# A change to a kernel

A Trainium2 kernel in Tile. Each change is traced through the code before it is run; then its result is given, and at the end why.

## The inputs

From the reference program:

~~~python
D_MODEL = 1024
BATCH = 1
SEQ = 2048
DEPTH = 1
DEC_BATCH = 8
DEC_SEQ = 4
PAST_LEN = 4096
PAGE_SIZE = 128
D_MIX = D_MODEL
N_HEADS_ATT = 8
HEAD_DIM = 64
D_ATT = N_HEADS_ATT * HEAD_DIM
N_GROUPS_SGU = 8
SGU_GROUP_DIM = 64
D_SGU = N_GROUPS_SGU * SGU_GROUP_DIM
CHUNK = 128
BRANCHES = ((128, 1), (512, 4), (2048, 16))
WINDOW = max(w for w, _ in BRANCHES)
Q_BLOCK = 128
N_BUCKETS = 32
MAX_DISTANCE = WINDOW
D_FF = -(-8 * D_MODEL // (3 * 256)) * 256
D_IN = 3 * D_ATT + 2 * D_SGU
EPS = 1e-6
NEG_INF = -1e30
kernel_name = "hymba_dilated_sgu_decoder_step"
_drawn_inputs = setup_inputs
def setup_inputs(seed: int = 0) -> dict:
    key = jax.random.key(seed)
    ks = jax.random.split(key, 20)
    wb = min(WINDOW, PAST_LEN)
    f32 = jnp.float32
    nrm = lambda k, shape: jax.random.normal(k, shape, dtype=f32)
    return {
        "x_prompt": nrm(ks[0], (BATCH, SEQ, D_MODEL)),
        "x_sample": nrm(ks[1], (DEC_BATCH, DEC_SEQ, D_MODEL)),
        "cache_k_win": nrm(ks[2], (DEPTH, DEC_BATCH, wb, N_HEADS_ATT, HEAD_DIM)),
        "cache_v_win": nrm(ks[3], (DEPTH, DEC_BATCH, wb, N_HEADS_ATT, HEAD_DIM)),
        "norm1_g": 1.0 + 0.02 * nrm(ks[4], (DEPTH, D_MODEL)),
        "w_in": nrm(ks[5], (DEPTH, D_MODEL, D_IN)) * D_MODEL ** -0.5,
        "sgu_ln_g": 1.0 + 0.02 * nrm(ks[6], (DEPTH, D_SGU)),
        "sgu_ln_b": 0.02 * nrm(ks[7], (DEPTH, D_SGU)),
        "sgu_w": nrm(ks[8], (DEPTH, N_GROUPS_SGU, CHUNK, CHUNK)) * CHUNK ** -0.5,
        "sgu_b": 1.0 + 0.02 * nrm(ks[9], (DEPTH, N_GROUPS_SGU, CHUNK)),
        "w_out": nrm(ks[10], (DEPTH, D_MIX, D_MODEL)) * D_MIX ** -0.5,
        "norm2_g": 1.0 + 0.02 * nrm(ks[11], (DEPTH, D_MODEL)),
        "w_gate": nrm(ks[12], (DEPTH, D_MODEL, D_FF)) * D_MODEL ** -0.5,
        "w_up": nrm(ks[13], (DEPTH, D_MODEL, D_FF)) * D_MODEL ** -0.5,
        "w_down": nrm(ks[14], (DEPTH, D_FF, D_MODEL)) * D_FF ** -0.5,
        "rel_bias": 0.5 * nrm(ks[15], (N_BUCKETS, N_HEADS_ATT)),
        "final_g": 1.0 + 0.02 * nrm(ks[16], (D_MODEL,)),
    }
def setup_inputs(seed=0):
    import zlib
    import numpy as np
    out = dict(_drawn_inputs(seed))
    spreads = {}
    factors = {'norm1_g': 2.871,
     'sgu_ln_g': 2.743,
     'sgu_ln_b': 2.849,
     'sgu_b': 4.716,
     'norm2_g': 4.571,
     'final_g': 2.854}
    for name, (base, spread) in spreads.items():
        noise = np.random.default_rng([zlib.crc32(name.encode()), seed]).standard_normal(out[name].shape)
        drawn = base * np.exp(spread * noise) if base else spread * noise
        out[name] = jnp.asarray(drawn.astype(out[name].dtype))
    for name, factor in factors.items():
        out[name] = (out[name] * factor).astype(out[name].dtype)
    return out
~~~

## The kernel

This version passes the check below. Parts that the changes do not touch are left out, as marked.

~~~python
import math
from contextlib import ExitStack
import numpy as np
import concourse.bass as bass
import concourse.tile as tile
from concourse import mybir
from concourse._compat import with_exitstack
from concourse.masks import make_identity
F32 = mybir.dt.float32
F32R = mybir.dt.float32r
AF = mybir.ActivationFunctionType
OP = mybir.AluOpType
# ... lines 13 to 16 left out
P = 128
T = 2048
NT = T // P
D = 1024
KD = D // P
H = 8
C = 64
DA = 512
# ... lines 25 to 27 left out
ST = 4
SR = SB * ST
# ... lines 30 to 40 left out
    def at(self, step, phase, fn, *args):
        self.events.append((step, self.PHASES.index(phase), self.n, fn, args))
        self.n += 1
# ... lines 44 to 49 left out
def hymba_step(ctx: ExitStack, tc: tile.TileContext, A: dict, O: dict):
    nc = tc.nc
    sync, act, dve, pool, pe = nc.sync, nc.scalar, nc.vector, nc.gpsimd, nc.tensor
    consts = ctx.enter_context(tc.tile_pool(name="consts", bufs=1))
# ... lines 54 to 56 left out
    turn = [0]
# ... lines 58 to 61 left out
    def ps_t(which=None):
        if which is None:
            which = turn[0]
            turn[0] ^= 1
        return psum.tile([P, 512], F32, name="ps_t%d" % which, tag="t%d" % which, bufs=1)
# ... lines 67 to 80 left out
    ident = consts.tile([P, P], F32, name="ident")
# ... lines 82 to 85 left out
    def small(tag, width, bufs, rows=P):
        return consts.tile([P, width], F32, name=tag, tag=tag, bufs=bufs)[:rows]
    def split_sb(hi, lo, src, eng_hi=None, eng_lo=None):
        if eng_hi is None:
            act.activation(hi, src, AF.Copy)
        else:
            eng_hi.tensor_copy(hi, src)
        (eng_lo or pool).tensor_sub(lo, src, hi.bitcast(F32))
# ... lines 94 to 102 left out
    def rstd_of(r, ss, n, rows, width):
        v = small("rs_v", width, 4, rows) if width == 1 else small("rs_vw", NT, 2, rows)[:, 0:width]
# ... lines 105 to 108 left out
    at = plan.at
# ... lines 110 to 115 left out
    def wide_tile(name):
        return rp.tile([P, 4, 512], F32R, name=name, tag="wide", bufs=2)
# ... lines 118 to 120 left out
    xp = left.enter_context(tc.tile_pool(name="xp", bufs=8))
    wp = left.enter_context(tc.tile_pool(name="wp", bufs=8))
    gate_stack = ExitStack()
    gp = gate_stack.enter_context(tc.tile_pool(name="gp", bufs=1, side="right"))
    sp = left.enter_context(tc.tile_pool(name="sp", bufs=1))
    def big_raw():
        return gp.tile([P, KD, P], F32, name="xr", tag="xr", bufs=2)
    def quad_tile():
        return gp.tile([P, 4, DA], F32, name="un", tag="un", bufs=2)
    xT = {}
    def x_load(t):
        xT[t, "r"] = r = big_raw()
        sync.dma_start(r, A["x_promptT"][:, t * P:(t + 1) * P].rearrange("(k p) t -> p k t", p=P))
    def x_split(t, eng_lo=None):
        xh = xp.tile([P, KD, P], F32R, name="xh", tag="xh")
        xl = xp.tile([P, KD, P], F32R, name="xl", tag="xl")
        split_sb(xh, xl, xT.pop((t, "r")), eng_lo=eng_lo)
        xT[t] = (xh, xl)
    ORDER = ("qkugv", "ugqkv")
    COL = {"q": 0, "k": DA, "v": 2 * DA, "u": 3 * DA, "g": 4 * DA}
    W = {}
    def w_load(n):
        half, ki, k = n // (5 * KD), n // KD % 5, n % KD
        c0 = COL[ORDER[half][ki]]
        W[n, "r"] = r = raw_tile()
        sync.dma_start(r, A["w_in"][k * P:(k + 1) * P, c0:c0 + 512])
    def w_split(n):
        r, k = W.pop((n, "r")), n % KD
        wh = wp.tile([P, 512], F32R, name="wh", tag="wh")
        wl = wp.tile([P, 512], F32R, name="wl", tag="wl")
        act.activation(wh, r, AF.Copy, scale=g1c[:, k:k + 1])
        dve.scalar_tensor_tensor(wl, r, g1c[:, k:k + 1], wh.bitcast(F32), op0=OP.mult, op1=OP.subtract)
        W[n] = (wh, wl)
    ss = gp.tile([P, NT], F32, name="ss")
    xn = {}
    def norm1_load(t):
        xn[t] = quad_tile()[:, 0:2]
        sync.dma_start(xn[t], A["x_prompt"][t * P:(t + 1) * P, :].rearrange("p (a b) -> p a b", a=2))
    def norm1_square(t):
        x = xn.pop(t)
# ... lines 161 to 167 left out
    lng = gp.tile([P, DA], F32, name="lng")
    lnb = gp.tile([P, DA], F32, name="lnb")
# ... lines 170 to 173 left out
    def gate_loads():
        mask["w"] = big_raw()
        sync.dma_start(mask["w"], A["sgu_wT"])
        mask["c"] = big_raw()[:, 0]
        sync.dma_start(mask["c"], A["causal"])
        sync.dma_start(sgb, A["sgu_bT"])
        sync.dma_start(lng, dap(A["sgu_ln_g"], 0, [[0, P], [1, DA]]))
        sync.dma_start(lnb, dap(A["sgu_ln_b"], 0, [[0, P], [1, DA]]))
        dve.memset(wbd, 0.0)
        sync.dma_start(sgbs, dap(A["sgu_bT"], 0, [[0, SB], [H, ST], [1, H]]))
        sync.dma_start(cms, A["causal_s"])
    def gate_diagonal(b):
        sync.dma_start(wbd[b * ST:(b + 1) * ST, :, b * ST:(b + 1) * ST], A["sgu_wT"][0:ST, :, 0:ST])
    def gate_masks():
        dve.tensor_mul(mask["w"], mask["w"], mask["c"].unsqueeze(1).broadcast_to([P, H, P]))
        split_sb(wg_h, wg_l, mask["w"])
        dve.tensor_mul(wbd, wbd, cms.unsqueeze(1).broadcast_to([SR, H, SR]))
    xs = consts.tile([P, KD, 2 * SR], F32R, name="xs", tag="cats").rearrange("p k (a b) -> p k a b", a=2)
    rstds = gp.tile([2 * SR, 2], F32, name="rstds")
    sss = gp.tile([2 * SR, 1], F32, name="sss")
    vns = gp.tile([SR, DA], F32, name="vns")
    def sample_load():
        mask["xn"] = quad_tile()[0:2 * SR, 0:2]
        for a in range(2):
            sync.dma_start(mask["xn"][a * SR:(a + 1) * SR], A["x_sample"].rearrange("p (a b) -> p a b", a=2))
        mask["xr"] = big_raw()[:, 0:2].rearrange("p a (b t) -> p (a b) t", t=SR)
        sync.dma_start(mask["xr"], A["x_sampleT"].rearrange("(k p) t -> p k t", p=P))
    def sample_split():
        act.activation(mask["xn"], mask["xn"], AF.Square, accum_out=sss)
        rstd_of(rstds[:, 0:1], sss, D, 2 * SR, 1)
        dve.tensor_scalar(rstds[:, 1:2], rstds[:, 0:1], 0.125, None, op0=OP.mult)
        act.activation(xs[:, :, 0, :], mask["xr"], AF.Copy)
# ... lines 206 to 213 stand in the diff
                o.append(ps_o())
            outs[half, ki, gi] = o
# ... lines 216 to 221 stand in the diff
            pe.matmul(o[j], xl[:, k, :], wh, start=False, stop=(k == KD - 1))
        if len(GROUPS[gi]) == 2 and half == 0:
            for z, w_ in enumerate((wh, wl)):
                pe.matmul(o[2][0:2 * SR, :], xs[:, k].rearrange("p a b -> p (a b)"), w_, start=(k == 0 and z == 0),
                          stop=(k == KD - 1 and z == 1))
    zn = {}
    def scaled(key, ps, t):
        zn[key, t] = z = zn_tile()
        act.activation(z, ps, AF.Copy, scale=(rstdn if key == "q" else rstd)[:, t:t + 1])
    def transposed(which, key, t):
        z = zn[key, t]
        pt = ps_t(0)
        for j in range(4):
            pe.transpose(pt[:, j * P:(j + 1) * P], z[:, j * P:(j + 1) * P], ident)
        thl = zn[which, t] = pair_tile()
        act.activation(thl[:, 0], pt, AF.Copy)
        dve.tensor_sub(thl[:, 1], pt, thl[:, 0].bitcast(F32))
    def store_transposed(which, t):
        thl = zn.pop((which, t)).rearrange("p z (a t) -> p z a t", a=4)
# ... lines 241 to 244 left out
    def value_split(t):
        z = zn["v", t].rearrange("p (h c) -> p h c", h=H)
        vv = zn["vv", t] = pair_tile().rearrange("p z t -> p (z t)").rearrange("p (h z c) -> p h z c", h=H, z=2)
        split_sb(vv[:, :, 0, :], vv[:, :, 1, :], z, eng_hi=dve)
    def store_values(t):
        sync.dma_start(v_d[t * P:(t + 1) * P], zn.pop(("vv", t)).bitcast(F32))
    def layer_norm_a(src, rows):
        st = small("bn", 6, 2, rows)
        mv = small("mv", 2, 3, rows)
        dve.bn_stats(st, src)
        dve.bn_aggr(mv, st)
        v = small("ln_v", 1, 3, rows)
        r = small("ln_r", 1, 3, rows)
# ... lines 258 to 260 left out
    def layer_norm_b(src, rows, mv, v, r):
        newton(r, v)
        dve.scalar_tensor_tensor(src, src, mv[:, 0:1], lng[:rows], op0=OP.subtract, op1=OP.mult)
        act.activation(src, src, AF.Copy, scale=r)
# ... lines 265 to 267 left out
    def gate_norm_b(t):
        layer_norm_b(zn["g", t], P, *zn.pop(("ln", t)))
    def gate_split(t):
        if t % 4 == 0:
            vn[t // 4] = (wide_tile("vnh"), wide_tile("vnl"))
        vh, vl = vn[t // 4]
        split_sb(vh[:, t % 4], vl[:, t % 4], zn.pop(("g", t)))
    def scaled_u(ps, t):
        if t % 4 == 0:
# ... lines 277 to 283 stand in the diff
            pg = pt[:, e * 256:(e + 1) * 256].rearrange("p (n c) -> p n c", n=4)
            for i, (w_, v_) in enumerate(((wg_h, vh), (wg_h, vl), (wg_l, vh))):
                pe.matmul(pg, w_[:, gg, :], v_[:, :, gg * C:(gg + 1) * C], start=(i == 0), stop=(i == 2))
        for e in range(2):
            gg = g2 * 2 + e
            u = un[g].rearrange("p n (g c) -> p n g c", g=H)[:, :, gg, :]
            dve.scalar_tensor_tensor(u, pt[:, e * 256:(e + 1) * 256].rearrange("p (n c) -> p n c", n=4),
                                     sgb[:, gg:gg + 1], u, op0=OP.add, op1=OP.mult)
    def gated(g, ct):
        zn["so", g, ct] = so = gp.tile([P, 512], F32, name="so", tag="so", bufs=2)
        pt = ps_t(0)
        for n in range(4):
            pe.transpose(pt[:, n * P:(n + 1) * P], un[g][:, n, ct * P:(ct + 1) * P], ident)
        act.activation(so, pt, AF.Copy)
    def store_gated(g, ct):
        sync.dma_start(cat_d[DA + ct * P:DA + (ct + 1) * P, g * 512:(g + 1) * 512], zn.pop(("so", g, ct)))
    def sample_rows(kind, ps):
# ... lines 301 to 306 left out
        act.activation(t_, ps[SR:2 * SR, :], AF.Copy, scale=sc[SR:2 * SR])
# ... lines 308 to 311 left out
    def sample_store(kind):
        z = zn["s", kind]
        sync.dma_start(zs_d["qkv".index(kind)], z)
        if kind != "q":
            sync.dma_start(dap(O[kind + "s"], (WB - ST) * DA, [[WB * DA, SB], [DA, ST], [1, DA]]), z)
# ... lines 317 to 320 left out
    def sample_gate():
        z = zn["s", "g"]
        sync.dma_start(O["sv"], z)
        pg = ps_t(0)
        for gg in range(H):
            cs = slice(gg * C, (gg + 1) * C)
            pe.matmul(pg[0:SR, cs], wbd[:, gg, :], z[:, cs], start=True, stop=True)
        for gg in range(H):
            cs = slice(gg * C, (gg + 1) * C)
            dve.scalar_tensor_tensor(vns[:, cs], pg[0:SR, cs], sgbs[:, gg:gg + 1], vns[:, cs], op0=OP.add, op1=OP.mult)
        sync.dma_start(cs_d[:, DA:D], vns)
    rb = gp.tile([33, H], F32, name="rb")
    bias_s = gp.tile([P, 3, 1, ST * H], F32, name="bias_s")
    tb = {}
    def table_loads():
        dve.memset(rb, 1.0)
        sync.dma_start(rb[0:32, :], A["rel_bias"])
        tb["12"] = big_raw().rearrange("p a b -> p (a b)")
        sync.dma_start(tb["12"][0:33, 0:768], A["oh12"])
        sync.dma_start(tb["12"][0:33, 768:1024], A["oh3"])
    def table(c0, n, dst):
        pt = ps_t(0)
        pe.matmul(pt[0:H, 0:n], rb, tb["12"][0:33, c0:c0 + n], start=True, stop=True)
        l_ = zn_tile()[0:H, 0:n]
        act.activation(l_, pt[0:H, 0:n], AF.Copy, scale=-1.0)
# ... lines 346 to 349 left out
    def sample_table_load():
        tb["s"] = [big_raw().rearrange("p (a b) t -> p a b t", a=2)[0:33] for _ in range(2)]
        for a in range(3):
            sync.dma_start(tb["s"][a // 2][:, a % 2], A["ohs"][:, a * ST:(a + 1) * ST, :])
    def sample_table():
        pt = ps_t(0)
        for a in range(3):
            for t in range(ST):
                i = a * ST + t
                pe.matmul(pt[:, i * H:(i + 1) * H], tb["s"][a // 2][:, a % 2, t, :], rb, start=True, stop=True)
# ... lines 360 to 367 stand in the diff
        if u == 2 and zi == 1:
            x = sp.tile([P, DA], F32, name="kn", tag="kn", bufs=2)
        else:
            x = sp.tile([P, DA], F32, name="kv", tag="kv", bufs=4)
        base = b * WB * DA
        if u == 0:
            n = NFAR + ST
            sync.dma_start(x[0:NFAR], dap(src, base + t * DA, [[16 * DA, NFAR], [1, DA]]))
            act.dma_start(x[NFAR:n], dap(src, base + 1920 * DA, [[DA, ST], [1, DA]]))
        elif u == 1:
            n = NMID
            sync.dma_start(x[0:n], dap(src, base + (1536 + t) * DA, [[4 * DA, n], [1, DA]]))
        else:
            n = P
            sync.dma_start(x[0:P - ST], dap(src, base + 1924 * DA, [[DA, P - ST], [1, DA]]))
# ... lines 383 to 394 stand in the diff
        pr, n = unit.pop(("pr", b, t, u))
# ... lines 396 to 404 stand in the diff
        pt = ps_t(0)
        for u in range(3):
            pe.transpose(pt[:, u * P:(u + 1) * P], S[:, u, bg * 4:bg * 4 + 4, :].rearrange("p b t -> p (b t)"), ident)
        nm = small("nm", 3, 2)
        pp = S[:, :, bg * 4:bg * 4 + 4, :].rearrange("p u b t -> p u (b t)")
        dve.tensor_reduce(nm[:, 0:1], pt[:, 0:3 * P], axis=AX.X, op=OP.max)
        dve.tensor_scalar(nm[:, 1:2], nm[:, 0:1], -1.0, None, op0=OP.mult)
        act.activation(pp, pt[:, 0:3 * P].rearrange("p (u t) -> p u t", u=3), AF.Exp, bias=nm[:, 1:2], accum_out=nm[:, 2:3])
        unit["p", bg] = (pp, nm)
    def softmax_b(bg):
        pp, nm = unit["p", bg]
        dve.reciprocal(nm[:, 2:3], nm[:, 2:3])
        dve.tensor_scalar(pp, pp, nm[:, 2:3], None, op0=OP.mult)
    def softmax_c(bg):
        pp, _ = unit.pop(("p", bg))
        pt = ps_t(0)
        for u in range(3):
            pe.transpose(pt[:, u * P:(u + 1) * P], pp[:, u], ident)
        unit["pT", bg] = pT = sp.tile([P, 3, 4, ST, H], F32, name="pT", tag="pT", bufs=1)
        act.activation(pT.rearrange("p u b t h -> p (u b t h)"), pt[:, 0:3 * P], AF.Copy)
# ... lines 425 to 430 stand in the diff
            dve.tensor_copy(hi, pT[:, u, bi])
            dve.tensor_sub(lo, pT[:, u, bi], hi.bitcast(F32))
    def near_probabilities(b):
        pT = unit["pT", b // 4]
        bi = b % 4
        unit["z1"] = z1 = sp.tile([P, 2, ST * H], F32R, name="z1", tag="z1", bufs=1)
        src = pT[:, 2, bi].rearrange("p t h -> p (t h)")
        dve.tensor_copy(z1[:, 0, :], src)
# ... lines 439 to 446 stand in the diff
        vh, vl, n = unit.pop(("vs", b, i))
# ... lines 448 to 459 stand in the diff
        unit["ao"] = ao = zn_tile()[0:ST]
        act.activation(ao, pa[0:ST, :], AF.Copy)
# ... lines 462 to 492 stand in the diff
    at(32, "misc", gate_loads)
    for b in range(SB):
        at(34 + b, "misc", gate_diagonal, b)
    at(44, "out", gate_masks)
    at(46, "misc", table_loads)
    at(50, "turn", table, 0, 512, l12_d[:, 0:512])
    at(51, "turn", table, 512, 256, l12_d[:, 512:768])
    at(52, "turn", table, 768, 256, l3_d)
    at(55, "misc", table_spread)
    at(55, "misc", sample_table_load)
    at(59, "turn", sample_table)
    for half in range(2):
        for ki, kind in enumerate(ORDER[half]):
# ... lines 506 to 513 stand in the diff
                    t = half * 8 + tj
                    e = e0 + (0 if last else 2 * j)
                    ps = lambda key=key, j=j: outs[key][j]
                    if kind == "u":
                        at(e, "out", lambda ps=ps, t=t: scaled_u(ps(), t))
                        continue
                    at(e, "early" if last else "out", lambda ps=ps, t=t, kind=kind: scaled(kind, ps(), t))
                    if kind in "qk":
                        which = "qk".index(kind)
                        at(e + 1, "turn", transposed, which, kind, t)
                        if kind == "k":
                            at(e + 1, "store", store_rows, kind, t)
                        at(e + 2, "store", store_transposed, which, t)
                    elif kind == "v":
                        at(e + 1, "turn", value_split, t)
                        at(e + 1, "store", store_rows, kind, t)
                        at(e + 2, "store", store_values, t)
                    else:
                        at(e + 1, "turn", gate_norm_a, t)
                        at(e + 2, "turn", gate_norm_b, t)
                        f = e + 4 + (3 if tj in (4, 5) else 0)
                        at(f, "turn", gate_split, t)
# ... lines 536 to 545 stand in the diff
                        at(e0 + 7, "store", sample_store, kind)
                    elif kind == "g":
                        at(e0 + 6, "out", sample_norm_a)
                        at(e0 + 7, "out", sample_norm_b)
                        at(e0 + 9, "turn", sample_gate)
    at(50, "misc", sample_start)
    key_units = [(b, t, u) for b in range(SB) for t in range(ST) for u in range(3)]
    key_steps = [60 + int(i / 1.5) for i in range(18)] + [72 + int(i / 0.85) for i in range(24)] + [101 + int(i / 1.15) for i in range(54)]
    for i, (b, t, u) in enumerate(key_units):
        s0 = key_steps[i]
        if u == 0:
            if t == 0:
# ... lines 558 to 584 stand in the diff
    hev = hev_stack.enter_context(tc.tile_pool(name="hev", bufs=1, side="right", reuse_waits="tile"))
    B0 = 240
    def hsmall(tag, width, bufs, rows=P):
        return hev.tile([P, width], F32, name=tag, tag=tag, bufs=bufs)[:rows]
    heads, loads, sts, fs = {}, {}, {}, {}
    def value_tile(n):
        if n % 3 == 1:
            return hev.tile([P, NT, 2 * C], F32R, name="ve", tag="v", bufs=1)
        return hv.tile([P, NT, 2 * C], F32R, name="v", tag="v", bufs=2)
    def load_head(h):
        d = heads[h] = {}
        rows = slice(h * C, (h + 1) * C)
        qk = hev if h % 2 == 0 else hod
        for nm, w_, parts in (("qh", 0, (0, 0)), ("k", 1, (0, 1)), ("ql", 0, (1, 1))):
            t_ = d[nm] = qk.tile([P, T], F32R, name=nm, tag="qk", bufs=3)
            for s in range(2):
                sync.dma_start(t_[s * C:(s + 1) * C, :].bitcast(F32), qk_d[w_, parts[s], rows, :])
# ... lines 602 to 607 left out
        if h == 0:
            t_ = d["vb"] = value_tile(2 * h + 1)
            for n0, n1 in ((0, 10), (10, NT)):
                sync.dma_start(t_[:, n0:n1].bitcast(F32), dap(v_d, n0 * P * H * 2 * C, [[H * 2 * C, P], [P * H * 2 * C, n1 - n0], [1, 2 * C]]))
                yield
        t_ = d["vp"] = value_tile(2 * h)
        sync.dma_start(t_.bitcast(F32), dap(v_d, h * 2 * C, [[NT * H * 2 * C, P], [H * 2 * C, NT], [1, 2 * C]]))
        yield
        if h > 0:
            t_ = d["vb"] = value_tile(2 * h + 1)
            sync.dma_start(t_.bitcast(F32), dap(v_d, h * 2 * C, [[H * 2 * C, P], [P * H * 2 * C, NT], [1, 2 * C]]))
            yield
    def band_scores(it):
# ... lines 621 to 625 left out
        n1 = 3 if nk == 5 else nk
        c0 = 512 - n1 * P
        segs = [(c0, 512, k0 * P)]
        if nk > n1:
            segs.append((512, 512 + (nk - n1) * P, (k0 + n1) * P))
        qs = slice(n * P, (n + 1) * P)
# ... lines 632 to 637 left out
        it.update(e=e, k0=k0, nk=nk, w=w)
# ... lines 639 to 642 left out
    def band_turn(it):
# ... lines 644 to 650 left out
        for a in range(0, nk, 3):
            m = min(3, nk - a)
            pt = ps_t()
            for i in range(m):
                c0 = (a + m - 1 - i) * P
                pe.transpose(pt[:, i * P:(i + 1) * P], e[:, c0:c0 + P], ident)
            p3 = pt[:, 0:m * P].rearrange("p (a b) -> p a b", a=m)
            s0 = (4 - (i0 + a + m - 1) + j) * 4 + j
            hh = grp["ph"][:, s0:s0 + 4 * (m - 1) + 1:4, :]
            act.activation(hh, p3, AF.Copy)
            it["lo"].append((grp["pl"][:, s0:s0 + 4 * (m - 1) + 1:4, :], p3, hh))
# ... lines 662 to 664 left out
    def band_values(it, part):
# ... lines 666 to 670 left out
        L = len(order)
# ... lines 672 to 678 left out
    def band_out(it):
        ob = ap_.tile([P, 512], F32, name="ob", tag="ob", bufs=2)
        act.activation(ob, it["grp"]["o"], AF.Copy)
        it["ob"] = ob
    def band_store(it):
        G, h, ob = it["n"] // 4, it["h"], it["ob"]
        sync.dma_start(dap(o_d, h * C * T + G * 512, [[DA * T, 2], [T, C], [1, 512]]), ob)
    def strided_scores(it):
# ... lines 687 to 689 left out
        for a in range(4):
            qs = bass.ds(r4 * 4 + a, P, step=NT)
# ... lines 692 to 704 left out
    def strided_turn(it):
        pt = ps_t()
# ... lines 707 to 711 left out
        it.update(eh=eh, el=el, lo=[(el, pt, eh)])
# ... lines 713 to 731 left out
    def stats(st):
        pt = ps_t()
# ... lines 734 to 739 left out
    def stats_load(h):
        s12[h] = hsmall("s12", 2 * NT, 2).rearrange("p (a t) -> p a t", a=2)
        sync.dma_start(s12[h], dap(st_d, h * 2 * T, [[NT, P], [T, 2], [1, NT]]))
    def weights_a(h, st):
        f = hsmall("f", 3 * NT, 2).rearrange("p (a t) -> p a t", a=3)
# ... lines 745 to 749 left out
    def weights_b(h, st, f):
        m = f[:, 2, :]
        dd = hsmall("dd", 2 * NT, 2).rearrange("p (a t) -> p a t", a=2)
# ... lines 753 to 756 left out
        dve.tensor_mul(f[:, 0:2, :], f[:, 0:2, :], m.unsqueeze(1).broadcast_to([P, 2, NT]))
    def weights_store(h, f):
        sync.dma_start(dap(f_d, h * 2 * T, [[NT, P], [T, 2], [1, NT]]), f[:, 0:2, :])
# ... lines 760 to 762 left out
    def merge_load(mg, h, t0, tiles):
        x, ff = mg[t0] = tiles()
        w, row = x.shape[-1], h * C
        sync.dma_start(x, dap(o_d, row * T + t0, [[T, P], [DA * T, 4], [1, w]]))
        for e in range(2):
            sync.dma_start(ff[e * C:(e + 1) * C], dap(f_d, (h + e) * 2 * T + t0, [[0, C], [T, 2], [1, w]]))
# ... lines 769 to 775 left out
    def merge_store(mg, h, t0):
        x = mg.pop(t0)[0][:, 0, :]
        sync.dma_start(cat_d[h * C:h * C + P, t0:t0 + x.shape[-1]], x)
    sgu = {}
    def sgu_weight(half, k):
        if k == 0:
            sgu["w"] = (wide_tile("swh"), wide_tile("swl"))
        sgu["r", k] = raw_tile()
        sync.dma_start(sgu["r", k], A["w_out"][DA + k * P:DA + (k + 1) * P, half * 512:(half + 1) * 512])
    def sgu_weight_split(k):
        split_sb(sgu["w"][0][:, k, :], sgu["w"][1][:, k, :], sgu.pop(("r", k)))
    def sgu_load(u, queue=sync):
        tt = u % NT
        sgu["r", u] = r = raw_tile()
        queue.dma_start(r.rearrange("p (k t) -> p k t", k=4), cat_d[DA:D, tt * P:(tt + 1) * P].rearrange("(k p) t -> p k t", p=P))
    def sgu_split(u, eng):
        r = sgu.pop(("r", u))
        c = pair_tile()
        split_sb(c[:, 0], c[:, 1], r, eng_hi=eng, eng_lo=eng or dve)
        c = c.rearrange("p z (k t) -> p z k t", k=4)
        sgu[u] = dict(ch=c[:, 0], cl=c[:, 1])
    def sgu_load_x(u, queue=sync):
        half, tt = u // NT, u % NT
        sgu["x", u] = x = zn_tile()
        queue.dma_start(x, A["x_prompt"][tt * P:(tt + 1) * P, half * 512:(half + 1) * 512])
# ... lines 801 to 808 left out
    def sgu_out(u):
        x = sgu["x", u]
        dve.tensor_add(x, x, sgu.pop(u)["o"])
    def sgu_store(u):
        half, tt = u // NT, u % NT
        sync.dma_start(x1_d[tt * P:(tt + 1) * P, half * 512:(half + 1) * 512], sgu.pop(("x", u)))
    cats = consts.tile([P, KD, 2 * SR], F32R, name="cats", tag="cats")
# ... lines 816 to 818 left out
    def sgu_sample_cat():
        c = sgu.pop("c")
        pt = ps_t()
        for a in range(2):
            for k in range(4):
                pe.transpose(pt[:, (a * 4 + k) * SR:(a * 4 + k + 1) * SR], c[:, a, k * P:(k + 1) * P], ident[0:SR, 0:SR])
        pt3 = pt[:, 0:KD * SR].rearrange("p (k t) -> p k t", k=KD)
        act.activation(cats[:, :, 0:SR], pt3, AF.Copy)
        dve.tensor_sub(cats[:, :, SR:2 * SR], pt3, cats[:, :, 0:SR].bitcast(F32))
    def sgu_sample_load(half):
        sgu["sx"] = zn_tile()[0:SR]
        sync.dma_start(sgu["sx"], A["x_sample"][:, half * 512:(half + 1) * 512])
    def sgu_sample():
        ps = sgu["sp"] = ps_t()
# ... lines 833 to 836 left out
    def sgu_sample_out():
        x, ps = sgu["sx"], sgu["sp"]
        tmp = zn_tile()[0:SR]
        act.activation(tmp, ps[SR:2 * SR], AF.Copy)
# ... lines 841 to 844 left out
    def begin(h):
        loads[h] = load_head(h)
        sts[h] = dict(t=hsmall("st", 4 * NT, 3).rearrange("p (a t) -> p a t", a=4))
    def load(h):
        next(loads[h])
    def scores(it):
        it.update(d=heads[it["h"]], st=sts[it["h"]]["t"])
        (strided_scores if it["kind"] == "s" else band_scores)(it)
    items = []
    for h in range(H):
        grp, grp_s = {}, {}
        part_s = [dict(kind="s", h=h, n=r4, grp=grp_s) for r4 in range(4)]
        part_b = []
        for n in range(NT):
# ... lines 859 to 872 stand in the diff
        if it["kind"] == "s":
            at(x + 1, "exp", strided_exp, it)
            at(x + 3, "turn", strided_turn, it)
            at(x + 4, "low", low_parts, it)
            at(x + 4, "values", strided_values, it)
            at(x + 5, "out", strided_out, it)
            if n == 3:
                at(x + 6, "out", strided_store, it)
            continue
        at(x + 1, "exp", band_exp, it)
        at(x + 2, "turn", band_turn, it)
        at(x + 3, "low", low_parts, it)
# ... lines 885 to 891 stand in the diff
            for y in range(9):
                at(x + y, "misc", load, h + 1)
        if n == NT - 1:
            end = h == H - 1
            y = x + 3 if end else x + 4
            at(x + 3, "scores" if end else "misc", lambda h=h: stats(sts[h]))
            at(y, "misc", lambda h=h: stats_store(h, sts[h]))
            at(y + 2, "misc", stats_load, h)
# ... lines 900 to 906 left out
                    at(x + 14 + 4 * ch, "misc", merge_load, mg, h - 1, ch * MC, merge_tiles)
                    at(x + 17 + 4 * ch, "misc", merge, mg, ch * MC, pool)
                    at(x + 20 + 4 * ch, "misc", merge_store, mg, h - 1, ch * MC)
    for k in range(4):
        at(226 + 2 * k, "misc", sgu_weight, 0, k)
        at(229 + 2 * k, "out", sgu_weight_split, k)
    at(B0 + 19, "misc", sgu_sample_cat_load)
    at(B0 + 22, "scores", sgu_sample_cat)
    at(B0 + 22, "misc", sgu_sample_load, 0)
    at(B0 + 24, "scores", sgu_sample)
# ... lines 917 to 923 stand in the diff
                at(x0 + 8 + k, "misc", sgu_weight, 1, k)
                at(x0 + 10 + k, "out", sgu_weight_split, k)
            x1 = [B0 + i for i, it in enumerate(items) if it["n"] == NT - 1][5]
            at(x1 + 6, "misc", sgu_sample_load, 1)
            at(x1 + 8, "scores", sgu_sample)
            at(x1 + 9, "scores", sgu_sample_out)
# ... lines 930 to 938 stand in the diff
            at(x0 + 9, "out", sgu_store, u)
        else:
            x0 = L + 6 + u - len(spots)
            at(x0 - 3, "misc", sgu_load, u, act)
            at(x0 - 1, "scores", sgu_split, u, None)
            at(x0 - 1, "misc", sgu_load_x, u, act)
            for part in range(4):
                at(x0, "values", sgu_part, u, part)
            at(x0, "out", sgu_out, u)
            at(x0 + 1, "early", sgu_store, u)
    plan.run(B0)
# ... lines 950 to 960 left out
    fc = left.enter_context(tc.tile_pool(name="fc", bufs=1, reuse_waits="tile"))
    TB = 8 * P + SR
# ... lines 963 to 967 left out
    pieces = [(src, dst, b, q) for src, dst in (("cache_k", "ks"), ("cache_v", "vs")) for b in range(SB) for q in range(8)]
    def roll(n):
        for src, dst, b, q in pieces[:n]:
            r0, r1 = q * 256, min((q + 1) * 256, WB - ST)
            sync.dma_start(O[dst][b, r0:r1, :], A[src][b, ST + r0:ST + r1, :])
        del pieces[:n]
# ... lines 974 to 978 left out
    def tick():
        clock[0] += 1
        while due and min(due)[0] <= clock[0]:
            fn, args = due.pop(min(due))
            fn(*args)
    gate, raws, wd = {}, {}, {}
    def load_gate(f):
        fs = slice(f * P, (f + 1) * P)
        for i, src in enumerate((A["w_gate"], A["w_up"])):
            raws["g", f, i] = w_ = fraw()
            sync.dma_start(w_.rearrange("p (k c) -> p k c", k=KD), src[:, fs].rearrange("(k p) c -> p k c", p=P))
            roll(1)
    def split_gate(f):
        gate[f] = []
        for i in range(2):
            wh, wl = gate_tiles()
            split_sb(wh, wl, raws.pop(("g", f, i)))
            gate[f].append((wh, wl))
    def load_down(f):
        raws["d", f] = w_ = fraw()
        sync.dma_start(w_, A["w_down"][f * P:(f + 1) * P, :])
        roll(1)
    def split_down(f):
        dh = fl.tile([P, 1024], F32R, name="dh", tag="dh", bufs=2)
        dl = fl.tile([P, 1024], F32R, name="dl", tag="dl", bufs=2)
        split_sb(dh, dl, raws.pop(("d", f)), eng_hi=dve)
        wd[f % FC] = (dh, dl)
    class Block:
        def __init__(self, b0, b1):
            self.b0, self.nt = b0, b1 - b0
            self.last = b1 == NT
# ... lines 1010 to 1020 left out
    def load_wo(B, half, k2):
        B.raw[half, k2] = w_ = fraw()
        sync.dma_start(w_.rearrange("p (a c) -> p a c", a=2),
                       A["w_out"][k2 * 2 * P:(k2 + 1) * 2 * P, half * 512:(half + 1) * 512].rearrange("(a p) c -> p a c", p=P))
    def split_wo(B, half, k2, tiles, eng_lo):
        wh, wl = tiles
        split_sb(wh, wl, B.raw.pop((half, k2)), eng_lo=eng_lo)
# ... lines 1028 to 1036 left out
    def split_cat(B, i, nk=4, eng_lo=None, between=False):
        if between:
            c = fc.tile([P, KD, TB], F32R, name="cx", tag="xh2").rearrange("p a b -> p (a b)")
# ... lines 1040 to 1043 left out
        split_sb(ch[:, :, 0:nk], cl[:, :, 0:nk], B.raw.pop(i)[:, :, 0:nk], eng_lo=eng_lo)
# ... lines 1045 to 1048 left out
    def out_unit(B, i, half, ks=range(4)):
        tick()
        hs = slice(half * 512, (half + 1) * 512)
        ps = ps_o()
        for k in ks:
            first, last = k == ks[0], k == ks[-1]
# ... lines 1055 to 1072 left out
    def rms_a(B, i):
        n = B.rows[i]
        xn = fx.tile([P, D], F32, name="xn2", tag="xn2", bufs=2)
        s1 = fl.tile([P, 3], F32, name="s1", tag="s1", bufs=4)
# ... lines 1077 to 1085 left out
    def norm2_a(B, i):
        n = B.rows[i]
        xn, s1 = rms_a(B, i)
# ... lines 1089 to 1095 left out
    def norm2_c(B, i, xn):
        n = B.rows[i]
        for kk in range(2):
            pt = ps_t()
# ... lines 1100 to 1106 left out
    def gate_unit(B, f, a, b):
# ... lines 1108 to 1111 left out
        for q_, (wh, wl) in enumerate(((gh, gl), (uh, ul))):
            for k in range(KD):
                if k % 4 == 0:
                    tick()
                ks = slice(k * P, (k + 1) * P)
# ... lines 1117 to 1129 left out
        for half in range(2):
# ... lines 1131 to 1144 left out
    def final_a(B, i):
# ... lines 1146 to 1152 left out
        s1 = fl.tile([P, 3], F32, name="s1", tag="s1", bufs=4)
# ... lines 1154 to 1178 left out
        for half in range(2):
# ... lines 1180 to 1200 left out
    for s, e, half, k2, eng in ((0, 2, 0, 0, dve), (0, 2, 0, 1, pool), (2, 4, 1, 0, dve), (4, 6, 1, 1, pool)):
# ... lines 1202 to 1217 left out
    for i, half, ks, n in units:
# ... lines 1219 to 1224 left out
    fl = right.enter_context(tc.tile_pool(name="fl", bufs=1, side="right", reuse_waits="tile"))
# ... lines 1226 to 1229 left out
    B.xh = fc.tile([P, KD, TB], F32R, name="xh2", tag="xh2")
    B.xl = fc.tile([P, KD, TB], F32R, name="xl2", tag="xl2")
# ... lines 1232 to 1236 left out
    for bi, B in enumerate(blocks):
        if bi:
            B.xh = fc.tile([P, KD, TB], F32R, name="xh2", tag="xh2")
            B.xl = fc.tile([P, KD, TB], F32R, name="xl2", tag="xl2")
# ... lines 1241 to 1341 left out
def _shape_constants():
# ... lines 1343 to 1359 left out
    headmask = np.repeat((rr[:, None] % H == np.arange(H)[None, :]).astype(np.float32), C, axis=1)
    sel = ((rr[:, None] % SR) // H == np.arange(ST)[None, :]).astype(np.float32)
# ... lines 1362 to 1390 left out
def kernel(**inputs):
# ... lines 1392 to 1394 left out
    arrays, A, O = {}, {}, {}
    for name, a in _arrays(inputs).items():
        arrays[f"in_{name}_dram"] = a
        A[name] = nc.dram_tensor(f"in_{name}_dram", a.shape, mybir.dt.from_np(a.dtype), kind="ExternalInput").ap()
    for name, shape in _OUT.items():
        O[name] = nc.dram_tensor(f"out_{name}_dram", shape, F32, kind="ExternalOutput").ap()
# ... lines 1401 to 1407 left out
~~~

## The check

Each version is built for the chip and then run in the instruction-level simulator with its race detector on. The run must end, and the outputs must be finite and agree with the reference within bounds. A version can fail by a data race, a semaphore race, a deadlock, NaN or inf, wrong values, a read of memory that it has not written, or a refusal by the build. The simulator fills memory that was never written with NaN and refuses most reads of bytes that still belong to an earlier tile. Tile gives a tile its slot at its first write; tiles of one tag take their slots in the order in which the code first writes them, while other ready work may be reordered; a deadlock over slots is found when the kernel is built.

## Change 1, to the kernel above

~~~diff
--- before.py
+++ after.py
@@ -206,8 +206,8 @@
         dve.tensor_sub(xs[:, :, 1, :], mask["xr"], xs[:, :, 0, :].bitcast(F32))
     GROUPS = ((0, 1, 2), (3, 4, 5), (6, 7))
     un, vn, outs = {}, {}, {}
-    def products(half, ki, gi, k):
-        if k == 0:
+    def products(half, ki, gi, k, only=None):
+        if k == 0 and not only:
             s = ps_s()
             o = [s[:, 0], s[:, 1]]
             if len(GROUPS[gi]) == 3 or half == 0:
@@ -216,6 +216,8 @@
         o = outs[half, ki, gi]
         wh, wl = W[(half * 5 + ki) * KD + k]
         for j, t in enumerate(GROUPS[gi]):
+            if only not in (None, j):
+                continue
             xh, xl = xT[half * 8 + t]
             pe.matmul(o[j], xh[:, k, :], wh, start=(k == 0), stop=False)
             pe.matmul(o[j], xh[:, k, :], wl, start=False, stop=False)
@@ -277,7 +279,7 @@
             un[t // 4] = quad_tile()
         act.activation(un[t // 4][:, t % 4], ps, AF.Copy, scale=rstd[:, t:t + 1])
     def gates(g, g2):
-        pt = ps_t(0)
+        pt = ps_t(g2 % 2 if g < 2 else 0)
         vh, vl = vn[g]
         for e in range(2):
             gg = g2 * 2 + e
@@ -360,8 +362,6 @@
         dve.tensor_copy(bias_s.rearrange("p a b c -> p (a b c)"), pt[:, 0:96])
     NFAR, NMID = 96, 96
     S = sp.tile([P, 3, SB, ST * H], F32, name="S_s")
-    z0 = sp.tile([P, 2, ST, 2, ST, H], F32R, name="z0")
-    hm = sp.tile([2 * SR, H, C], F32, name="hm")
     sel = sp.tile([2 * SR, ST], F32, name="sel")
     unit = {}
     def unit_load(key, src, zi, u, b, t):
@@ -383,12 +383,12 @@
             sync.dma_start(x[P - ST:P], zs_d[zi, b * ST:(b + 1) * ST, :])
         unit[key] = (x, n)
     def query_load(b, t):
-        unit["q", b, t] = q = sp.tile([P, DA], F32, name="qb", tag="qv", bufs=2)
+        unit["q", b, t] = q = sp.tile([P, DA], F32, name="qb", tag="qv", bufs=3)
         act.dma_start(q, dap(zs_d, (b * ST + t) * DA, [[0, P], [1, DA]]))
     def key_unit(b, t, u, eng):
         x, n = unit["k", b, 2] if u == 2 else unit.pop(("k", b, t, u))
         q = unit["q", b, t]
-        pr = sp.tile([P, DA], F32, name="pr", tag="pr", bufs=2)
+        pr = sp.tile([P, DA], F32, name="pr", tag="pr", bufs=3)
         eng.tensor_mul(pr[0:n], x[0:n], q[0:n])
         unit["pr", b, t, u] = (pr, n)
     def key_sum(b, t, u):
@@ -396,9 +396,12 @@
         dve.reduce_sum(S[0:n, u, b, t * H:(t + 1) * H], pr[0:n].rearrange("p (h c) -> p h c", h=H), axis=AX.X)
     def sample_start():
         dve.memset(S, 0.0)
+        sync.dma_start(sel, A["sel"])
+    def values_start():
+        unit["z0"] = z0 = sp.tile([P, 2, ST, 2, ST, H], F32R, name="z0", tag="kn", bufs=2)
         dve.memset(z0.bitcast(F32), 0.0)
-        sync.dma_start(hm.rearrange("p h c -> p (h c)"), A["headmask"])
-        sync.dma_start(sel, A["sel"])
+        unit["hm"] = sp.tile([P, DA], F32, name="hm", tag="kn", bufs=2)[0:2 * SR]
+        sync.dma_start(unit["hm"], A["headmask"])
     def sample_bias():
         dve.tensor_add(S, S, bias_s.broadcast_to([P, 3, SB, ST * H]))
     def softmax_a(bg):
@@ -425,6 +428,7 @@
     def probabilities(b):
         pT = unit["pT", b // 4]
         bi = b % 4
+        z0 = unit["z0"]
         for u in range(2):
             hi = bass.AP(tensor=z0.tensor, offset=z0.offset + u * ST * 2 * SR, ap=[list(z0.ap[0]), [2 * SR + H, ST], [1, H]])
             lo = bass.AP(tensor=z0.tensor, offset=z0.offset + u * ST * 2 * SR + SR, ap=[list(z0.ap[0]), [2 * SR + H, ST], [1, H]])
@@ -439,8 +443,8 @@
         dve.tensor_sub(z1[:, 1, :], src, z1[:, 0, :].bitcast(F32))
     def value_unit_split(b, i, u, t):
         x, n = unit.pop(("v", b, i))
-        vh = sp.tile([P, DA], F32R, name="vh", tag="qv", bufs=2)
-        vl = sp.tile([P, DA], F32R, name="vl", tag="pr", bufs=2)
+        vh = sp.tile([P, DA], F32R, name="vh", tag="qv", bufs=3)
+        vl = sp.tile([P, DA], F32R, name="vl", tag="pr", bufs=3)
         split_sb(vh[0:n], vl[0:n], x[0:n], eng_lo=pool if i % 2 else dve)
         unit["vs", b, i] = (vh, vl, n)
     def value_unit(b, i, u, t):
@@ -448,12 +452,12 @@
         if i == 0:
             unit["po"] = ps_t(1)
         po = unit["po"]
-        lt = unit["z1"].rearrange("p l t -> p (l t)") if u == 2 else z0[:, u, t].rearrange("p l t h -> p (l t h)")
+        lt = unit["z1"].rearrange("p l t -> p (l t)") if u == 2 else unit["z0"][:, u, t].rearrange("p l t h -> p (l t h)")
         pe.matmul(po[0:2 * SR], lt[0:n], vh[0:n], start=(i == 0), stop=False)
         pe.matmul(po[0:2 * SR], lt[0:n], vl[0:n], start=False, stop=(i == 8))
     def sample_out_a():
-        unit["om"] = om = sp.tile([P, DA], F32, name="om", tag="pr", bufs=2)[0:2 * SR]
-        dve.tensor_mul(om, unit["po"][0:2 * SR], hm.rearrange("p h c -> p (h c)"))
+        unit["om"] = om = sp.tile([P, DA], F32, name="om", tag="pr", bufs=3)[0:2 * SR]
+        dve.tensor_mul(om, unit["po"][0:2 * SR], unit["hm"])
     def sample_out_b():
         unit["pa"] = pa = ps_t(0)
         pe.matmul(pa[0:ST, :], sel, unit["om"], start=True, stop=True)
@@ -462,31 +466,45 @@
     def sample_out_c(b):
         sync.dma_start(cs_d[b * ST:(b + 1) * ST, 0:DA], unit["ao"])
     sync.dma_start(g1c, A["norm1_c"])
-    w_load(0)
-    x_load(0)
-    w_split(0)
-    x_split(0, dve)
-    for t in (1, 2):
-        x_load(t)
-        w_load(t)
-        x_split(t, dve)
-        w_split(t)
-    for n in range(3, 2 * 5 * KD):
+    def x_half(t, z):
+        xT[t, z] = r = sp.tile([P, DA], F32, name="kv", tag="kv", bufs=4).rearrange("p (k t) -> p k t", k=4)
+        if z == 0:
+            xT[t] = (xp.tile([P, KD, P], F32R, name="xh", tag="xh"), xp.tile([P, KD, P], F32R, name="xl", tag="xl"))
+        sync.dma_start(r, A["x_promptT"][z * 512:(z + 1) * 512, t * P:(t + 1) * P].rearrange("(k p) t -> p k t", p=P))
+    def x_half_split(t, z):
+        ks = slice(z * 4, z * 4 + 4)
+        xh, xl = xT[t]
+        split_sb(xh[:, ks], xl[:, ks], xT.pop((t, z)), eng_lo=pool if t else dve)
+    first = [("w", 0), ("x", 0, 0), ("w", 1), ("w", 2), ("w", 3), ("x", 1, 0), ("x", 2, 0), ("w", 4), ("x", 0, 1), ("w", 5), ("x", 1, 1),
+             ("w", 6), ("x", 2, 1), ("w", 7)]
+    act.activation(small("rs_v", 1, 4), ident[:, 0:1], AF.Copy)
+    w_first = [wide_tile("w0"), wide_tile("w1")]
+    for n in range(len(first) + 4):
+        if n >= 4:
+            (w_split if first[n - 4][0] == "w" else x_half_split)(*first[n - 4][1:])
+        if n < len(first):
+            if first[n][0] == "w":
+                k = first[n][1]
+                W[k, "r"] = w_first[k // 4][:, k % 4].bitcast(F32)
+                sync.dma_start(W[k, "r"], A["w_in"][k * P:(k + 1) * P, 0:512])
+            else:
+                x_half(*first[n][1:])
+    for n in range(KD, 2 * 5 * KD):
         need = n // KD * 24 + n % KD
         at(max(need - 7, -1), "misc", w_load, n)
         at(max(need - 4, -1), "out" if need > 4 else "misc", w_split, n)
-    for t in range(3, 8):
-        at(2 * t - 6, "misc", x_load, t)
-        at(2 * t - 4, "out", x_split, t)
+    for t, s0, s1 in ((3, -1, 1), (4, 0, 2), (5, 2, 4), (6, 4, 6), (7, 6, 8)):
+        at(s0, "misc", x_load, t)
+        at(s1, "out", x_split, t, pool if t > 4 else dve)
     for j in range(8):
         s0 = 105 + 4 * j if j < 3 else 117 + 3 * (j - 3) if j < 6 else 127 + 3 * (j - 6)
         at(s0 - 3, "misc", x_load, 8 + j)
         at(s0, "out", x_split, 8 + j, dve if j % 2 else pool)
-    n1 = [(0, 2), (1, 3), (3, 5), (5, 7), (7, 9), (9, 11), (11, 13), (13, 15)] + [(17 + 2 * i, 19 + 2 * i) for i in range(8)]
+    n1 = [(0, 3), (1, 4), (4, 6), (7, 9), (9, 11), (10, 12), (12, 14), (13, 15)] + [(18 + 3 * i, 22 + 3 * i) for i in range(8)]
     for t, (a, b) in enumerate(n1):
         at(a, "misc", norm1_load, t)
-        at(b, "out", norm1_square, t)
-    for s0, a, b in ((6, 0, 3), (12, 3, 6), (16, 6, 8), (36, 8, 16)):
+        at(b, "misc", norm1_square, t)
+    for s0, a, b in ((7, 0, 3), (13, 3, 6), (16, 6, 8), (46, 8, 16)):
         at(s0, "early", norm1_scale, a, b)
     at(13, "misc", sample_load)
     at(15, "out", sample_split)
@@ -506,8 +524,13 @@
             for gi, tiles in enumerate(GROUPS):
                 start = ((half * 5 + ki) * 3 + gi) * 8
                 for k in range(KD):
-                    at(start + k, "values", products, half, ki, gi, k)
-                e0 = start + 8
+                    if start == 0:
+                        for j in range(3):
+                            n = 3 * k + j
+                            at(k, "values", products, half, ki, gi, n // 12 * 4 + n % 4, n % 12 // 4)
+                    else:
+                        at(start + k, "values", products, half, ki, gi, k)
+                e0 = start + (8 if start else 10)
                 last = e0 == 240
                 key = (half, ki, gi)
                 for j, tj in enumerate(tiles):
@@ -536,10 +559,10 @@
                         if tj % 4 == 3:
                             g = t // 4
                             for x in range(4):
-                                at(f + 1 + x, "turn", gates, g, x)
+                                at(f + 2 + x, "turn", gates, g, x)
                             for x in range(4):
-                                at(f + 5 + x, "turn", gated, g, x)
-                                at(f + 5 + x + 1, "store", store_gated, g, x)
+                                at(f + 6 + x, "turn", gated, g, x)
+                                at(f + 6 + x + 1, "store", store_gated, g, x)
                 if half == 0 and gi == 2:
                     at(e0 + 6, "out", lambda key=key, kind=kind: sample_rows(kind, outs[key][2]))
                     if kind in "qkv":
@@ -558,27 +581,28 @@
                 at(s0 - 2, "misc", unit_load, ("k", b, 2), A["cache_k"], 1, 2, b, 0)
             at(s0 - 2, "misc", query_load, b, t)
         if u < 2:
-            at(s0 - 2, "misc", unit_load, ("k", b, t, u), A["cache_k"], 1, u, b, t)
-        at(s0, "out", key_unit, b, t, u, pool if i < 66 and u > 0 else dve)
+            at(s0 - 3, "misc", unit_load, ("k", b, t, u), A["cache_k"], 1, u, b, t)
+        at(s0, "out", key_unit, b, t, u, pool if u == 1 or u == 2 and not 18 <= i < 42 else dve)
         at(s0 + 1, "out", key_sum, b, t, u)
     at(151, "early", sample_bias)
+    at(151, "out", values_start)
     V0 = 160
     for bg in range(2):
-        s0 = V0 - 8 + bg * 36
+        s0 = V0 - 8 + bg * 33
         at(s0, "turn", softmax_a, bg)
         at(s0 + 2, "early", softmax_b, bg)
-        at(s0 + 3, "turn", softmax_c, bg)
+        at(s0 + (5 if bg else 3), "turn", softmax_c, bg)
     for b in range(SB):
         s0 = V0 + 19 * b // 2
         at(s0 - 3, "misc", near_probabilities, b)
         at(s0, "early", probabilities, b)
         for i, (u, t) in enumerate([(2, 0)] + [(u, t) for u in range(2) for t in range(ST)]):
             at(s0 + i - 3, "misc", unit_load, ("v", b, i), A["cache_v"], 2, u, b, t)
-            at(s0 + i - 1, "out", value_unit_split, b, i, u, t)
+            at(s0 + i - 2, "out", value_unit_split, b, i, u, t)
             at(s0 + i, "out", value_unit, b, i, u, t)
         at(s0 + 9, "early", sample_out_a)
-        at(s0 + 9, "out", sample_out_b)
-        at(s0 + 10, "store", sample_out_c, b)
+        at(s0 + 10, "turn", sample_out_b)
+        at(s0 + 11, "store", sample_out_c, b)
     plan.run(190)
     gate_stack.close()
     hev_stack = ExitStack()
@@ -859,14 +883,14 @@
             if n % 4 == 0:
                 grp = {}
             part_b.append(dict(kind="b", h=h, n=n, grp=grp))
-        items += part_s + part_b if h else part_b[0:4] + part_s + part_b[4:]
+        items += part_s + part_b if h else part_b[0:8] + part_s + part_b[8:]
     L = B0 + len(items) - 1
     at(222, "misc", begin, 0)
     for y in range(7):
         at((222, 222, 224, 224, 226, 226, 228)[y], "misc", load, 0)
     at(232, "misc", load, 0)
-    for y in range(2):
-        at(B0 + 3, "early", load, 0)
+    at(B0 + 3, "early", load, 0)
+    at(B0 + 3, "store", load, 0)
     for i, it in enumerate(items):
         x, h, n = B0 + i, it["h"], it["n"]
         at(x, "scores", scores, it)
@@ -885,7 +909,7 @@
         if n % 4 == 3:
             for part in range(3):
                 at(x + 3 + part, "values", band_values, it, part)
-            at(x + 6, "early" if n == NT - 1 or (h == 0 and n == 3) else "mid", band_out, it)
+            at(x + 6, "early" if n == NT - 1 or (h == 0 and n == 7) else "mid", band_out, it)
             at(x + 7, "early", band_store, it)
         if n == 2 and h < H - 1:
             at(x, "misc", begin, h + 1)
@@ -917,7 +941,7 @@
     at(B0 + 25, "scores", sgu_sample_out)
     at(B0 + 27, "misc", sgu_sample_store, 0)
     spots = [B0 + i for i, it in enumerate(items) if it["kind"] == "b" and it["n"] in (3, 7, 11)]
-    del spots[NT + 1], spots[0]
+    del spots[NT + 1], spots[1]
     for u in range(2 * NT):
         if u == NT:
             for k in range(4):
@@ -930,9 +954,9 @@
             at(x1 + 11, "out", sgu_sample_store, 1)
         if u < len(spots):
             x0 = spots[u]
-            at(x0, "misc", sgu_load, u)
+            at(x0 if u else B0 - 4, "misc", sgu_load, u)
             at(x0 + 2, "out", sgu_split, u, pool)
-            at(x0 + 2, "misc", sgu_load_x, u)
+            at(x0 + 2 if u else x0, "misc", sgu_load_x, u)
             for part, y in enumerate((5, 6, 6, 7)):
                 at(x0 + y, "values", sgu_part, u, part)
             at(x0 + 8, "out", sgu_out, u)
~~~

### Trace

1. The diff, in order:
   - `products` gains `only`: one PSUM allocation per group, one `j` per call.
   - `gates` takes `ps_t(g2 % 2 if g < 2 else 0)`: PSUM tags t0, t1.
   - `z0`, `hm` leave their own slots in `sp` for tag "kn"; "qv" and "pr" go from 2 to 3 slots.
   - `values_start` is new; `sel` stays in `sample_start`.
   - The start-up loads use "wide" for weights and "kv" for x halves, and a Copy into "rs_v" is added.
   - x, norm1, gate, key, softmax and value steps move.
   - Head 0's strided items come after eight band items; `spots`, the early `band_out` and the last head-0 load move.

2. `products`, group 0. With n = 3k+j the call is (n//12*4 + n%4, n%12//4). n=0..3 gives k 0..3 with only=0; n=4 gives k=0, only=1; n=11 gives k=3, only=2; n=12 gives k=4, only=0; n=23 gives k=7, only=2. All 24 pairs occur once, k ascending per j. Does `not only` allocate twice? only=0 with k=0 occurs once, and only=1, 2 are truthy. The other groups pass None and allocate at k=0.

3. Does running j in sequence break accumulation? The Trainium skill's PSUM page says `first_mm` clears bits over the whole 2 KiB bank. Each o[j] is 512 fp32 wide, a whole bank, with `start=(k == 0)` on its first product only. The sample block needs two tiles, so group 0 skips it.

4. Group 0 ends at step 7, and its outputs run at 10, 12, 14 through `e0 = start + (8 if start else 10)`. Group 2 allocates at 16, after all three. `last = e0 == 240` still names start 232.

5. Start-up. `W[k, "r"] = w_first[k // 4][:, k % 4].bitcast(F32)` is DMA-written before `w_split` pops it four entries later. Eight slices of [128,512] fit two [128,4,512] tiles. The next "wide" use is `gate_split`, past step 80. Weights 8 and up keep `w_load`; the loop starts at `KD`.

6. x halves: six kv tiles, at entries 1, 5, 6, 8, 10, 12. Entry 5 loads after entry 1 splits in the same trip; the fifth tile (10) reuses entry 1's slot. `xT[t]` is made at z=0, and z=1 of each t comes later (8, 10, 12). Both halves of `xh` and `xl` are written: ks 0..3 and 4..7. The source rows z*512..z*512+511 become [128,4,128], matching. Eight x tiles and eight weight tiles meet xp and wp with 8 slots each.

7. x 3..7 load at -1, 0, 2, 4, 6 and split at 1, 2, 4, 6, 8; group 1 starts at 8 with tiles 3..5, split by 4. The two xr slots turn over in order.

8. norm1. The third load is at 4, after square 0 at 3; the fourth at 7, after square 1 at 4. Scales follow their squares: (0,3) at 7 after square 2 at 6, (3,6) at 13 after 12, (6,8) at 16 after 15, (8,16) at 46 after 43. One place differs: `sample_load` at 13 takes the slot of tile 6, squared at 14. Is that a cycle? That square needs only the load issued at 12, so the sample load merely waits. `un[0]` starts at 56.

9. `gates` on t1: g<2 finishes near step 107, and the other t1 user in this stage, `unit["po"]`, starts at 160. The slot is released through the reads in the same function. Does vn[1] collide with gates of g=0? With group e0, the last gate is e0+4+2+3 = e0+9 and tile 4's split is e0+2+4+3 = e0+9, same phase; the gate event is registered earlier, and the slot wait covers the rest. `gated` starts at f+6, after the last gate at f+5.

10. "kn": z0 is 2*4*2*4*8 = 512 floats, 2048 bytes, as a kn tile. The last key unit (i=95) is at 101+int(53/1.15) = 147, and `values_start` runs at 151. z0 takes batch 6's slot, hm batch 7's. The memset covers all of z0 before `probabilities(0)` at 160; `headmask` lands in 64 rows and `om` reads those 64. Value loads have zi=2, so they use kv, not kn, and both tiles stay live. Space: -2048-2048 for z0 and hm, +2048+2048 for qv and pr: zero.

11. "pr" around batches 0 and 1: vl(0,8) at 166, vl(1,0) at 167, vl(1,1) at 168, om(0) at 169, vl(1,2) at 169. om takes vl(0,8)'s slot, released by `value_unit` 8 at 168. vl(1,2) needs `value_unit(1,0)`, whose `po` needs om's read of the old po; that om already has its slot. vl(1,4) at 171 needs `sample_out_b` at 170. With 10-step spacing om(1) at 178 takes vl(1,7)'s slot. No cycle.

12. Softmax group 1: a at 185, b at 187, c at 190. pT has one slot; `probabilities(3)` at 188 is its last old reader, and `near_probabilities(4)` at 195 reads the new one. c uses no `gp` tile, so closing `gate_stack` at 190 does not touch it.

13. Key loads now start at 57; the new-token rows (`zs_d`) for kn are read from 58, after `sample_store` of k at 55. The Pool `tensor_mul` has SBUF operands only, legal for GpSimd.

14. Head 0 order. Strided items sit at 248..251 and read vp at 252..255; the two last loads of head 0 are both at 243, in generator order. Tag "v" with 2 slots: vp0, vp1, then vb1 waits for vp0's strided reads, four steps later than before. Those reads need scores and vp0, already loaded. Can the sync queue's wait block them? Band 7's ob store queues behind it; band 3 and band 7 fill the two ob slots without needing a store. The strided PSUM and output-tile lines are left out, so this is open only through unseen lines.

15. `del spots[NT + 1], spots[1]` removes index 17 and then head 0's n=7, matching the moved strided block and the early `band_out` for n==7. The count stays 22. `sgu_load(0)` at 236 reads `cat_d` columns stored near step 101; the split is at 245.

16. The riskiest new access is z0 and hm in kn; it is closed by the last key unit at 147 against 151, and by value loads using kv. The remaining doubt is slot waits around vb1 in head 0. No printed line gives a fault, so a pass is forecast.

Verdict before the run: it passes the check (chance of passing: 83 in 100).

### Result

The version passed the check.

## Why change 1 passed

A near version deadlocked:

~~~text
DeadlockException: Deadlock detected!
Tile xr_150 (needed by I-153, InstDMACopy from kernel.py::474) is waiting for a slot of tag 'xr' (without tag= or offset=, a tile's tag is its name) of pool 'gp' (bufs=2); all of that tag's slots are held by xr_122, xr_142.
If the tiles on a line above must be live at the same time, raise bufs= for their tag or give some of them another tag.
  line 1420, in kernel: with tile.TileContext(nc) as tc:
~~~

From that version to this one (the hunks that bear on the fault; 6 others are left out):

~~~diff
--- before.py
+++ after.py
@@ -468,37 +468,42 @@
     sync.dma_start(g1c, A["norm1_c"])
     def x_half(t, z):
+        xT[t, z] = r = sp.tile([P, DA], F32, name="kv", tag="kv", bufs=4).rearrange("p (k t) -> p k t", k=4)
         if z == 0:
-            xT[t, "r"] = big_raw()
             xT[t] = (xp.tile([P, KD, P], F32R, name="xh", tag="xh"), xp.tile([P, KD, P], F32R, name="xl", tag="xl"))
-        ks = slice(z * 4, z * 4 + 4)
-        sync.dma_start(xT[t, "r"][:, ks], A["x_promptT"][z * 512:(z + 1) * 512, t * P:(t + 1) * P].rearrange("(k p) t -> p k t", p=P))
+        sync.dma_start(r, A["x_promptT"][z * 512:(z + 1) * 512, t * P:(t + 1) * P].rearrange("(k p) t -> p k t", p=P))
     def x_half_split(t, z):
         ks = slice(z * 4, z * 4 + 4)
         xh, xl = xT[t]
-        split_sb(xh[:, ks], xl[:, ks], xT[t, "r"][:, ks], eng_lo=dve)
+        split_sb(xh[:, ks], xl[:, ks], xT.pop((t, z)), eng_lo=pool if t else dve)
     first = [("w", 0), ("x", 0, 0), ("w", 1), ("w", 2), ("w", 3), ("x", 1, 0), ("x", 2, 0), ("w", 4), ("x", 0, 1), ("w", 5), ("x", 1, 1),
              ("w", 6), ("x", 2, 1), ("w", 7)]
-    for n, v in enumerate(first + [None, None]):
-        if v:
-            (w_load if v[0] == "w" else x_half)(*v[1:])
-        if n >= 2:
-            v = first[n - 2]
-            (w_split if v[0] == "w" else x_half_split)(*v[1:])
+    act.activation(small("rs_v", 1, 4), ident[:, 0:1], AF.Copy)
+    w_first = [wide_tile("w0"), wide_tile("w1")]
+    for n in range(len(first) + 4):
+        if n >= 4:
+            (w_split if first[n - 4][0] == "w" else x_half_split)(*first[n - 4][1:])
+        if n < len(first):
+            if first[n][0] == "w":
+                k = first[n][1]
+                W[k, "r"] = w_first[k // 4][:, k % 4].bitcast(F32)
+                sync.dma_start(W[k, "r"], A["w_in"][k * P:(k + 1) * P, 0:512])
+            else:
+                x_half(*first[n][1:])
     for n in range(KD, 2 * 5 * KD):
         need = n // KD * 24 + n % KD
         at(max(need - 7, -1), "misc", w_load, n)
         at(max(need - 4, -1), "out" if need > 4 else "misc", w_split, n)
-    for t in range(3, 8):
-        at(2 * t - 6, "misc", x_load, t)
-        at(2 * t - 4, "out", x_split, t)
+    for t, s0, s1 in ((3, -1, 1), (4, 0, 2), (5, 2, 4), (6, 4, 6), (7, 6, 8)):
+        at(s0, "misc", x_load, t)
+        at(s1, "out", x_split, t, pool if t > 4 else dve)
     for j in range(8):
         s0 = 105 + 4 * j if j < 3 else 117 + 3 * (j - 3) if j < 6 else 127 + 3 * (j - 6)
         at(s0 - 3, "misc", x_load, 8 + j)
         at(s0, "out", x_split, 8 + j, dve if j % 2 else pool)
-    n1 = [(0, 2), (1, 3), (3, 5), (5, 7), (7, 9), (9, 11), (11, 13), (13, 15)] + [(17 + 2 * i, 19 + 2 * i) for i in range(8)]
+    n1 = [(0, 3), (1, 4), (4, 6), (7, 9), (9, 11), (10, 12), (12, 14), (13, 15)] + [(18 + 3 * i, 22 + 3 * i) for i in range(8)]
     for t, (a, b) in enumerate(n1):
         at(a, "misc", norm1_load, t)
-        at(b, "out", norm1_square, t)
-    for s0, a, b in ((6, 0, 3), (12, 3, 6), (16, 6, 8), (36, 8, 16)):
+        at(b, "misc", norm1_square, t)
+    for s0, a, b in ((7, 0, 3), (13, 3, 6), (16, 6, 8), (46, 8, 16)):
         at(s0, "early", norm1_scale, a, b)
     at(13, "misc", sample_load)
~~~

The place most easily broken is the start-up load order. `first` interleaves halves: ("x", 0, 0), ("x", 1, 0) and ("x", 2, 0) are entries 1, 5 and 6, but ("x", 0, 1) is entry 8 and ("x", 1, 1) is entry 10. A raw tile that spans both halves cannot be released before its second half is loaded and split.

The near version did that: `xT[t, "r"] = big_raw()` at z == 0, tag "xr", `bufs=2`. The third tile's first write, entry 6, needs a slot held by the first or second tile, whose second halves are loaded only at entries 8 and 10, later on the same sync queue. The message shows this: xr_150 waits, and xr_122 and xr_142 hold both slots. Line 474, counted from the hunk header, is the `sync.dma_start` of `x_half`, which first writes x tiles 0, 1 and 2 in that order, so xr_150 is x tile 2 and the holders are x tiles 0 and 1.

The passing version gives each half its own tile, `tag="kv", bufs=4`, whose last read is its own `x_half_split`. The fifth half, entry 10, takes entry 1's slot, split in trip 5. The sixth, entry 12, takes entry 5's slot, split in trip 9. Both splits precede their reuse. The rule comes from the message together with the code's order.

The trace in hindsight. The forecast was right. Step 6 decided it: it counted six half tiles on four "kv" slots and gave the fifth the slot of entry 1. It did not close the sixth, which takes entry 5's slot, and step 16 ranked z0 and hm in "kn" as the riskiest access. Step 11 relied on the order of phases within a step, and step 12 on where `plan.run(190)` stops; both lines are left out. Step 14 left the strided PSUM and output tiles open. The pass settles, for the build and simulator, the doubt about vb1 waiting on vp0; no run on a chip is shown.

To carry over. When a load is split into interleaved halves, list the order of first writes per tag and check that no tile holding a slot has its last load or its last read queued, directly or through what it needs, behind the write that reuses that slot.
